# A change to a kernel

A Trainium2 kernel in Tile for eight cores. Each change is traced through the code before it is run; then its result is given, and at the end why.

## The inputs

From the reference program:

~~~python
D_MODEL = 1024
BATCH = 1
SEQ = 256
DEPTH = 2
N_MIXERS = 2
EPS = 1e-6
A_HEADS = 16
A_KV_HEADS = 4
A_HEAD_DIM = D_MODEL // A_HEADS
A_GROUP = A_HEADS // A_KV_HEADS
A_QKV_DIM = (A_HEADS + 2 * A_KV_HEADS) * A_HEAD_DIM
WINDOW = 128
ROPE_THETA = 10000.0
B_HEADS = 8
B_HEAD_DIM = D_MODEL // B_HEADS
B_KEY_DIM = B_HEADS * B_HEAD_DIM
B_IN_DIM = 4 * B_KEY_DIM + 2 * B_HEADS
CONV_WIDTH = 4
CHUNK = 64
D_FF = 3584
N_EXPERTS = 8
TOP_K = 2
kernel_name = "hybrid_swa_sink_gdn_moe"
_drawn_inputs = setup_float32
def setup_float32(seed: int = 0) -> dict:
    key = jax.random.key(0)
    ks = iter(jax.random.split(key, 32))
    n_a = (DEPTH + 1) // 2
    n_b = DEPTH // 2
    def normal(shape, scale):
        return jax.random.normal(next(ks), shape, jnp.float32) * scale
    def gain(shape):
        return 1.0 + 0.02 * jax.random.normal(next(ks), shape, jnp.float32)
    x = jax.random.normal(next(ks), (BATCH, SEQ, D_MODEL), jnp.float32)
    dt = jnp.exp(jax.random.uniform(next(ks), (n_b, B_HEADS), jnp.float32, math.log(1e-3), math.log(1e-1)))
    dt_bias = dt + jnp.log(-jnp.expm1(-dt))
    a_log = jnp.log(jax.random.uniform(next(ks), (n_b, B_HEADS), jnp.float32, 1.0, 16.0))
    return {
        'x': x,
        'a_norm': gain((n_a, D_MODEL)),
        'a_w_qkv': normal((n_a, D_MODEL, A_QKV_DIM), D_MODEL ** -0.5),
        'a_b_qkv': normal((n_a, A_QKV_DIM), 0.02),
        'a_sinks': normal((n_a, A_HEADS), 1.0),
        'a_w_o': normal((n_a, A_HEADS * A_HEAD_DIM, D_MODEL), (A_HEADS * A_HEAD_DIM) ** -0.5),
        'f_norm': gain((n_a, D_MODEL)),
        'f_w_gate': normal((n_a, D_MODEL, D_FF), D_MODEL ** -0.5),
        'f_w_up': normal((n_a, D_MODEL, D_FF), D_MODEL ** -0.5),
        'f_w_down': normal((n_a, D_FF, D_MODEL), D_FF ** -0.5),
        'b_norm': gain((n_b, D_MODEL)),
        'b_w_in': normal((n_b, D_MODEL, B_IN_DIM), D_MODEL ** -0.5),
        'b_conv_w': normal((n_b, CONV_WIDTH, 3 * B_KEY_DIM), CONV_WIDTH ** -0.5),
        'b_a_log': a_log,
        'b_dt_bias': dt_bias,
        'b_o_norm': gain((n_b, B_HEAD_DIM)),
        'b_w_o': normal((n_b, B_KEY_DIM, D_MODEL), B_KEY_DIM ** -0.5),
        'm_norm': gain((n_b, D_MODEL)),
        'm_w_router': normal((n_b, D_MODEL, N_EXPERTS), D_MODEL ** -0.5),
        'm_w_gate': normal((n_b, N_EXPERTS, D_MODEL, D_FF), D_MODEL ** -0.5),
        'm_w_up': normal((n_b, N_EXPERTS, D_MODEL, D_FF), D_MODEL ** -0.5),
        'm_w_down': normal((n_b, N_EXPERTS, D_FF, D_MODEL), D_FF ** -0.5),
        'final_norm': gain((D_MODEL,)),
    }
def setup_float32(seed=0):
    import zlib
    import numpy as np
    out = dict(_drawn_inputs(seed))
    spreads = {}
    factors = {}
    for name, (base, spread) in spreads.items():
        noise = np.random.default_rng([zlib.crc32(name.encode()), seed]).standard_normal(out[name].shape)
        drawn = base * np.exp(spread * noise) if base else spread * noise
        out[name] = __import__('jax').numpy.asarray(drawn.astype(out[name].dtype))
    for name, factor in factors.items():
        out[name] = (out[name] * factor).astype(out[name].dtype)
    return out
def setup_inputs():
    return {k: jnp.asarray(v).astype(jnp.bfloat16) for k, v in setup_float32(0).items()}
~~~

## The kernel

This version passes the check below.

~~~python
import math
import numpy as np
import concourse.bass as bass
from concourse import mybir
from concourse.kernels.custom_comms.mesh import tile_mesh_allgather_device, tile_mesh_alltoall_device
G = [list(range(8))]
ALL = ("core_a", "core_b", "hbm")
BF = mybir.dt.bfloat16
F32 = mybir.dt.float32
H = mybir.dt.float16
ALU = mybir.AluOpType
AF = mybir.ActivationFunctionType
AX = mybir.AxisListType
EPS = 1e-6
NEG = -1e30
def input_shard_spec():
    return {
        "a_w_o": (None, None, ALL),
        "a_sinks": (None, ALL),
        "f_norm": (None, ALL),
        "f_w_gate": (None, None, ALL),
        "f_w_up": (None, None, ALL),
        "f_w_down": (None, ALL, None),
        "b_norm": (None, ALL),
        "b_a_log": (None, ALL),
        "b_dt_bias": (None, ALL),
        "b_w_o": (None, None, ALL),
        "m_w_router": (None, ALL, None),
        "m_w_gate": (None, ALL, None, None),
        "m_w_up": (None, ALL, None, None),
        "m_w_down": (None, ALL, None, None),
    }
def _consts():
    p = np.arange(128)
    ident = np.eye(128, dtype=np.float32)
    tri = (p[:, None] <= p[None, :]).astype(np.float32)
    stri = (p[:, None] < p[None, :]).astype(np.float32)
    def blk(n):
        return (p[:, None] // n == p[None, :] // n).astype(np.float32)
    upper = stri
    lower = stri.T
    u16 = -upper * blk(16)
    l16 = -lower * blk(16)
    offs = []
    for n in (32, 64, 128):
        m = blk(n) - blk(n // 2)
        offs += [upper * m, lower * m]
    mprev = np.where(p[None, :] > p[:, None], 0.0, NEG).astype(np.float32)
    mcur = np.where(p[None, :] <= p[:, None], 0.0, NEG).astype(np.float32)
    ones = np.ones((128, 128), np.float32)
    cb = np.stack([ident, stri, ones, mprev, mcur], 1)
    cf = np.stack([ident, tri, tri, upper, lower, u16, l16] + offs, 1)
    inv = 1.0 / (10000.0 ** (np.arange(0, 64, 2, dtype=np.float32) / 64))
    ang = np.arange(256, dtype=np.float32)[:, None] * inv[None, :]
    c, s = np.cos(ang), np.sin(ang)
    C = np.concatenate([c, c], 1).reshape(2, 128, 1, 64).repeat(3, 2).transpose(1, 0, 2, 3)
    S = np.concatenate([-s, s], 1).reshape(2, 128, 1, 64).repeat(3, 2).transpose(1, 0, 2, 3)
    rope = np.stack([C, S], 1).reshape(128, 2, 384).astype(np.float32)
    eye8 = np.eye(8, dtype=np.float32)[:, None, :].repeat(128, 1)
    return cb, cf, rope, eye8
class Arena:
    def __init__(self, pool):
        self.pool, self.placed, self.n, self.held = pool, [], 0, {}
    def reserve(self, key, nbytes, life):
        self.held[key] = self._place(nbytes, life)
    def __call__(self, shape, dt, name, life):
        size = int(np.prod(shape[1:])) * (4 if dt == F32 else 2)
        self.n += 1
        off = self.held.pop(name) if name in self.held else self._place(size, life)
        return self.pool.tile(list(shape), dt, name=f"{name}_{self.n}", offset=off)
    def _place(self, size, life):
        size = (size + 31) // 32 * 32
        a, b = life
        busy = sorted((o, o + z) for o, z, c, d in self.placed if not (d < a or c > b))
        off = 0
        for lo, hi in busy:
            if off + size <= lo:
                break
            off = max(off, hi)
        self.placed.append((off, size, a, b))
        return off
    @property
    def extent(self):
        return max(o + z for o, z, _, _ in self.placed)
def kernel(tc, ins, outs):
    nc = tc.nc
    out = outs[0]
    cb_np, cf_np, rope_np, eye_np = _consts()
    import ml_dtypes
    cb_d = nc.inline_tensor(cb_np.astype(ml_dtypes.bfloat16), name="cb_d")
    cf_d = nc.inline_tensor(cf_np, name="cf_d")
    rope_d = nc.inline_tensor(rope_np, name="rope_d")
    eye_d = nc.inline_tensor(eye_np, name="eye_d")
    pid = nc.partition_id()
    from contextlib import ExitStack
    with ExitStack() as st:
        A = Arena(st.enter_context(tc.sbuf_pool(name="arena", bufs=1)))
        ps = st.enter_context(tc.psum_pool(name="ps", bufs=1))
        def pmm():
            return ps.tile([128, 2, 256], F32, name="mm", tag="mm", bufs=4)
        def ptr(shape, dt):
            return ps.tile(shape, dt, name="tr", tag="tr", bufs=2)
        def psm(shape):
            return ps.tile(shape, F32, name="sm", tag="sm", bufs=2)
        MM = nc.tensor.matmul
        for nm in ("mg", "mu"):
            A.reserve(nm, 57344, (0, 9))
        for c in range(7):
            A.reserve(f"md{c}", 8192, (8, 10))
        A.reserve("he", 14336, (9, 10))
        x_sb = A([128, 2, 1024], BF, "x_sb", (0, 1))
        xv = ins["x"][0, :, :].rearrange("(t p) d -> p t d", p=128)
        nc.sync.dma_start(out=x_sb[:, 0, :], in_=xv[:, 0, :])
        nc.scalar.dma_start(out=x_sb[:, 1, :], in_=xv[:, 1, :])
        cb = A([128, 5, 128], BF, "cb", (0, 11))
        nc.sync.dma_start(out=cb[:], in_=cb_d[:, :, :])
        rows = A([32, 128], BF, "rows", (0, 1))
        nc.scalar.dma_start(out=rows[0:8, :], in_=ins["a_norm"][0, :].rearrange("(k p) -> k p", p=128))
        wq = A([128, 8, 256], BF, "wq", (0, 1))
        wv_ = ins["a_w_qkv"][0, :, :].rearrange("(k p) c -> p k c", p=128)
        nc.sync.dma_start(out=wq[:, :, 0:128], in_=wv_[:, :, bass.ds(pid * 128, 128)])
        kvoff = (pid // 2) * 64
        nc.sync.dma_start(out=wq[:, :, 128:192], in_=wv_[:, :, bass.ds(kvoff + 1024, 64)])
        nc.sync.dma_start(out=wq[:, :, 192:256], in_=wv_[:, :, bass.ds(kvoff + 1280, 64)])
        biasb = A([128, 256], BF, "biasb", (0, 1))
        bq = ins["a_b_qkv"]
        nc.scalar.dma_start(out=biasb[:, 0:128], in_=bq[0:1, bass.ds(pid * 128, 128)].broadcast_to([128, 128]))
        nc.scalar.dma_start(out=biasb[:, 128:192], in_=bq[0:1, bass.ds(kvoff + 1024, 64)].broadcast_to([128, 64]))
        nc.scalar.dma_start(out=biasb[:, 192:256], in_=bq[0:1, bass.ds(kvoff + 1280, 64)].broadcast_to([128, 64]))
        rope = A([128, 2, 384], F32, "rope", (0, 1))
        nc.sync.dma_start(out=rope[:], in_=rope_d[:, :, :])
        sinkb = A([128, 2], BF, "sinkb", (0, 1))
        nc.scalar.dma_start(out=sinkb[:], in_=ins["a_sinks"][0:1, :].broadcast_to([128, 2]))
        xo = A([128, 2, 128], BF, "xo", (0, 2))
        nc.scalar.dma_start(out=xo[:], in_=xv[:, :, bass.ds(pid * 128, 128)])
        wo = A([128, 8, 128], BF, "wo", (0, 2))
        nc.sync.dma_start(out=wo[:], in_=ins["a_w_o"][0, :, :].rearrange("(k p) c -> p k c", p=128))
        nc.scalar.dma_start(out=rows[8:16, :], in_=ins["m_norm"][0, :].rearrange("(k p) -> k p", p=128))
        nc.scalar.dma_start(out=rows[16:17, :], in_=ins["f_norm"][0:1, :])
        nc.scalar.dma_start(out=rows[17:18, :], in_=ins["b_norm"][0:1, :])
        nc.scalar.dma_start(out=rows[18:19, :], in_=ins["b_o_norm"][0:1, :])
        nc.scalar.dma_start(out=rows[19:20, :], in_=ins["m_norm"][0:1, bass.ds(pid * 128, 128)])
        for j in range(3):
            nc.scalar.dma_start(out=rows[20 + 4 * j:24 + 4 * j, :],
                                in_=ins["b_conv_w"][0, :, bass.ds(pid * 128 + j * 1024, 128)])
        cf = A([128, 13, 128], F32, "cf", (0, 6))
        nc.sync.dma_start(out=cf[:], in_=cf_d[:, :, :])
        oneh = A([128, 8], F32, "oneh", (0, 8))
        nc.scalar.dma_start(out=oneh[:], in_=eye_d[bass.ds(pid, 1), :, :].rearrange("a p e -> (a p) e"))
        alog = A([128, 2], BF, "alog", (0, 6))
        nc.scalar.dma_start(out=alog[:, 0:1], in_=ins["b_a_log"][0:1, :].broadcast_to([128, 1]))
        nc.scalar.dma_start(out=alog[:, 1:2], in_=ins["b_dt_bias"][0:1, :].broadcast_to([128, 1]))
        fnb = A([128, 128], BF, "fnb", (0, 11))
        nc.scalar.dma_start(out=fnb[:], in_=ins["final_norm"][bass.ds(pid * 128, 128)].unsqueeze(0).broadcast_to([128, 128]))
        wr = A([128, 8], BF, "wr", (0, 7))
        nc.scalar.dma_start(out=wr[:], in_=ins["m_w_router"][0, :, :])
        ch = A([128, 128], H, "ch", (0, 11))
        nc.vector.tensor_copy(ch[:], cb[:, 0, :])
        identh = ch[:]
        identb, strib, onesb = cb[:, 0, :], cb[:, 1, :], cb[:, 2, :]
        identf, trif, causf, upf, lof = (cf[:, i, :] for i in range(5))
        wg = A([128, 8, 448], BF, "wg", (0, 3))
        nc.sync.dma_start(out=wg[:], in_=ins["f_w_gate"][0, :, :].rearrange("(k p) c -> p k c", p=128))
        wu = A([128, 8, 448], BF, "wu", (0, 3))
        nc.sync.dma_start(out=wu[:], in_=ins["f_w_up"][0, :, :].rearrange("(k p) c -> p k c", p=128))
        wd = A([112, 4, 1024], BF, "wd", (0, 3))
        nc.sync.dma_start(out=wd[:], in_=ins["f_w_down"][0, :, :].rearrange("(j p) c -> p j c", p=112))
        win = A([128, 8, 4, 128], BF, "win", (0, 5))
        wiv = ins["b_w_in"][0, :, :].rearrange("(k p) c -> p k c", p=128)
        for j in range(4):
            nc.sync.dma_start(out=win[:, :, j, :], in_=wiv[:, :, bass.ds(pid * 128 + j * 1024, 128)])
        wba = A([128, 8, 16], BF, "wba", (0, 5))
        nc.sync.dma_start(out=wba[:], in_=wiv[:, :, 4096:4112])
        wob = A([128, 8, 128], BF, "wob", (0, 7))
        nc.sync.dma_start(out=wob[:], in_=ins["b_w_o"][0, :, :].rearrange("(k p) c -> p k c", p=128))
        eps = A([128, 1], F32, "eps", (0, 11))
        nc.vector.memset(eps[:], EPS)
        lnq = A([128, 1], F32, "lnq", (0, 11))
        nc.vector.memset(lnq[:], math.log(128 ** -0.5))
        iot = A([128, 256], F32, "iot", (0, 8))
        nc.gpsimd.iota(iot[:], pattern=[[1, 256]], base=0, channel_multiplier=0, allow_small_or_imprecise_dtypes=True)
        onef = A([128, 1], F32, "onef", (0, 11))
        nc.vector.memset(onef[:], 1.0)
        mg = A([128, 8, 3584], BF, "mg", (0, 9))
        mu = A([128, 8, 3584], BF, "mu", (0, 9))
        mgv = ins["m_w_gate"][0, 0, :, :].rearrange("(k p) c -> p k c", p=128)
        muv = ins["m_w_up"][0, 0, :, :].rearrange("(k p) c -> p k c", p=128)
        mdv = ins["m_w_down"][0, 0, :, :].rearrange("(j p) c -> p j c", p=128)
        for c in range(7):
            sl = slice(c * 512, (c + 1) * 512)
            nc.sync.dma_start(out=mg[:, :, sl], in_=mgv[:, :, sl])
            nc.sync.dma_start(out=mu[:, :, sl], in_=muv[:, :, sl])
        rp = ptr([128, 32], BF)
        nc.tensor.transpose(rp[:], rows[:], identb[0:32, 0:32])
        cols = A([128, 32], F32, "cols", (0, 11))
        nc.vector.tensor_copy(cols[:], rp[:])
        def rstd_of(ss, n, name, ph, shape=(128, 2)):
            lt = A(list(shape), F32, name + "l", ph)
            nc.scalar.activation(lt[:], ss, AF.Ln, bias=eps[:], scale=1.0 / n)
            rt = A(list(shape), F32, name + "r", ph)
            nc.scalar.activation(rt[:], lt[:], AF.Exp, scale=-0.5)
            return rt
        ssx = A([128, 2], F32, "ssx", (1, 1))
        junk = A([128, 1024], BF, "junk", (0, 11))
        for t in range(2):
            nc.scalar.activation(junk[:], x_sb[:, t, :], AF.Square, accum_out=ssx[:, t:t + 1])
        rx = rstd_of(ssx[:], 1024, "rx", (1, 1))
        xT = A([128, 8, 256], H, "xT", (1, 1))
        for k in range(8):
            tp = ptr([128, 256], BF)
            for t in range(2):
                nc.tensor.transpose(tp[:, t * 128:(t + 1) * 128], x_sb[:, t, k * 128:(k + 1) * 128], identb)
            nc.vector.tensor_scalar(xT[:, k, :], tp[:], cols[:, k:k + 1], None, ALU.mult)
        qp = pmm()
        qkv = A([128, 2, 256], F32, "qkv", (1, 1))
        for t in range(2):
            for k in range(8):
                MM(qp[:, t, :], xT[:, k, t * 128:(t + 1) * 128], wq[:, k, :], start=(k == 0), stop=(k == 7))
            nc.vector.scalar_tensor_tensor(qkv[:, t, :], qp[:, t, :], rx[:, t:t + 1], biasb[:], ALU.mult, ALU.add)
        q6 = qkv[:, :, 0:192].rearrange("p t (h f) -> p t h f", f=64)
        r1 = A([128, 2, 192], F32, "r1", (1, 1))
        r2 = A([128, 2, 192], F32, "r2", (1, 1))
        C = rope[:, 0, :].rearrange("p (t c) -> p t c", t=2)
        S = rope[:, 1, :].rearrange("p (t c) -> p t c", t=2)
        nc.vector.tensor_tensor(r1[:], qkv[:, :, 0:192], C, ALU.mult)
        for t in range(2):
            src = qkv[:, t, 0:192].rearrange("p (h f) -> p h f", f=64)
            dst = r2[:, t, :].rearrange("p (h f) -> p h f", f=64)
            sv = S[:, t, :].rearrange("p (h f) -> p h f", f=64)
            nc.gpsimd.tensor_tensor(dst[:, :, 0:32], src[:, :, 32:64], sv[:, :, 0:32], ALU.mult)
            nc.gpsimd.tensor_tensor(dst[:, :, 32:64], src[:, :, 0:32], sv[:, :, 32:64], ALU.mult)
        qk = A([128, 2, 192], H, "qk", (1, 1))
        nc.vector.tensor_tensor(qk[:], r1[:], r2[:], ALU.add)
        v_sb = A([128, 2, 64], H, "v_sb", (1, 1))
        nc.scalar.copy(v_sb[:], qkv[:, :, 192:256])
        qT = A([128, 256], H, "qT", (1, 1))
        kT = A([128, 256], H, "kT", (1, 1))
        tq = ptr([128, 2, 256], H)
        for t in range(2):
            ts = slice(t * 128, (t + 1) * 128)
            nc.tensor.transpose(tq[:, 0, ts], qk[:, t, 0:128], identh)
            nc.tensor.transpose(tq[0:64, 1, ts], qk[:, t, 128:192], identh)
            nc.tensor.transpose(tq[64:128, 1, ts], qk[:, t, 128:192], identh)
        nc.vector.tensor_copy(qT[:], tq[:, 0, :])
        nc.scalar.copy(kT[:], tq[:, 1, :])
        nsink = A([128, 2], F32, "nsink", (1, 1))
        nc.vector.tensor_scalar(nsink[:], sinkb[:], -1.0, None, ALU.mult)
        op_ = pmm()
        for b in range(2):
            nk = 128 * (b + 1)
            qs = slice(b * 128, (b + 1) * 128)
            sp = [pmm(), pmm()]
            mx = A([128, 2], F32, "mx", (1, 1))
            den = A([128, 4], F32, "den", (1, 1))
            for h in range(2):
                hs = slice(h * 64, (h + 1) * 64)
                MM(sp[h][:, 0, 0:nk], qT[hs, qs], kT[hs, 0:nk], start=True, stop=False)
                if b == 1:
                    MM(sp[h][:, 0, 0:256], identb, cb[:, 3:5, :].rearrange("p a b -> p (a b)"), start=False, stop=True)
                else:
                    MM(sp[h][:, 0, 0:128], identb, cb[:, 4, :], start=False, stop=True)
                nc.vector.tensor_reduce(mx[:, h:h + 1], sp[h][:, 0, 0:nk], AX.X, ALU.max)
                nc.vector.tensor_scalar(mx[:, h:h + 1], mx[:, h:h + 1], -0.125, nsink[:, h:h + 1], ALU.mult, ALU.min)
                pr = A([128, 256], H, "pr", (1, 1))
                nc.scalar.activation(pr[:, 0:nk], sp[h][:, 0, 0:nk], AF.Exp, bias=mx[:, h:h + 1], scale=0.125, accum_out=den[:, h:h + 1])
                nc.scalar.activation(den[:, 2 + h:3 + h], sinkb[:, h:h + 1], AF.Exp, bias=mx[:, h:h + 1], scale=1.0)
                nc.vector.tensor_tensor(den[:, h:h + 1], den[:, h:h + 1], den[:, 2 + h:3 + h], ALU.add)
                nc.vector.reciprocal(den[:, h:h + 1], den[:, h:h + 1])
                nc.vector.tensor_scalar(pr[:, 0:nk], pr[:, 0:nk], den[:, h:h + 1], None, ALU.mult)
                tp = ptr([128, 256], H)
                pT = A([128, 256], H, "pT", (1, 1))
                for c in range(b + 1):
                    nc.tensor.transpose(tp[:, c * 128:(c + 1) * 128], pr[:, c * 128:(c + 1) * 128], identh)
                nc.vector.tensor_copy(pT[:, 0:nk], tp[:, 0:nk])
                for c in range(b + 1):
                    MM(op_[hs, 0, qs], v_sb[:, c, :], pT[:, c * 128:(c + 1) * 128], start=(c == 0), stop=(c == b))
        oT = A([128, 256], H, "oT", (1, 2))
        nc.vector.tensor_copy(oT[:], op_[:, 0, :])
        oall = A([128, 8, 256], H, "oall", (1, 2))
        tile_mesh_allgather_device(tc, oall[:], oT[:], "R P F -> S P R F", replica_groups=G)
        hp = pmm()
        for k in range(8):
            MM(hp[:, 0, :], wo[:, k, :], oall[:, k, :], start=(k == 0), stop=False)
        for t in range(2):
            MM(hp[:, 0, t * 128:(t + 1) * 128], xo[:, t, :], identb, start=False, stop=(t == 1))
        def emit_h(src, name, ncol, ph):
            msgf = A([128, 130], F32, name + "msg", ph)
            msg = msgf[:].bitcast(H)
            nc.scalar.activation(msg[:, 0:256], src, AF.Copy, scale=cols[:, ncol:ncol + 1])
            sq = A([128, 256], F32, name + "sq", ph)
            nc.vector.tensor_tensor(sq[:], src, src, ALU.mult)
            sp = psm([128, 2])
            for t in range(2):
                MM(sp[:, t:t + 1], sq[:, t * 128:(t + 1) * 128], onef[:], start=True, stop=True)
            nc.vector.tensor_copy(msgf[:, 128:130], sp[:])
            gaf = A([128, 8, 130], F32, name + "ga", ph)
            ga = gaf[:].bitcast(H)
            tile_mesh_allgather_device(tc, gaf[:], msgf[:], "R P F -> S P R F", replica_groups=G)
            ssum = A([128, 2], F32, name + "ss", ph)
            nc.vector.tensor_reduce(ssum[:], gaf[:, :, 128:130].rearrange("p s t -> p t s"), AX.X, ALU.add)
            rc = rstd_of(ssum[:], 1024, name, ph)
            bp = psm([128, 256])
            for t in range(2):
                MM(bp[:, t * 128:(t + 1) * 128], rc[:, t:t + 1].broadcast_to([128, 128]), identf, start=True, stop=True)
            rb = A([128, 256], F32, name + "rb", ph)
            nc.vector.tensor_copy(rb[:], bp[:])
            return ga, rc, rb
        h1 = A([128, 256], F32, "h1", (2, 4))
        nc.vector.tensor_copy(h1[:], hp[:, 0, :])
        ga, rc, rb = emit_h(h1[:], "e1", 16, (2, 3))
        hid = A([112, 4, 256], H, "hid", (3, 3))
        for j in range(4):
            gp = pmm()
            js = slice(j * 112, (j + 1) * 112)
            for w_, i in ((wg, 0), (wu, 1)):
                for k in range(8):
                    MM(gp[0:112, i, :], w_[:, k, js], ga[:, k, 0:256], start=(k == 0), stop=(k == 7))
            t1 = A([112, 2, 256], F32, "t1", (3, 3))
            nc.vector.tensor_tensor(t1[:], gp[0:112, :, :], rb[0:112, :].unsqueeze(1).broadcast_to([112, 2, 256]), ALU.mult)
            sg = A([112, 256], F32, "sg", (3, 3))
            nc.scalar.activation(sg[:], t1[:, 0, :], AF.Silu)
            nc.vector.tensor_tensor(hid[:, j, :], sg[:], t1[:, 1, :], ALU.mult)
        snd = A([128, 8, 256], H, "snd", (3, 4))
        for s2 in range(4):
            dp = pmm()
            for i in range(2):
                s = s2 * 2 + i
                for j in range(4):
                    MM(dp[:, i, :], wd[:, j, s * 128:(s + 1) * 128], hid[:, j, :], start=(j == 0), stop=(j == 3))
            if s2 % 2:
                nc.scalar.copy(snd[:, 2 * s2:2 * s2 + 2, :], dp[:])
            else:
                nc.vector.tensor_copy(snd[:, 2 * s2:2 * s2 + 2, :], dp[:])
        rec = A([128, 8, 256], H, "rec", (3, 4))
        tile_mesh_alltoall_device(tc, rec[:], snd[:], "R P S F -> S P R F", replica_groups=G)
        rp2 = pmm()
        for s in range(8):
            MM(rp2[:, 0, :], identh, rec[:, s, :], start=(s == 0), stop=(s == 7))
        h2 = A([128, 256], F32, "h2", (4, 7))
        nc.vector.tensor_tensor(h2[:], rp2[:, 0, :], h1[:], ALU.add)
        ga, rc, rb = emit_h(h2[:], "e2", 17, (4, 6))
        h2t = A([128, 2, 128], F32, "h2t", (4, 7))
        tp2 = ptr([128, 2, 128], F32)
        for t in range(2):
            nc.tensor.transpose(tp2[:, t, :], h2[:, t * 128:(t + 1) * 128], identf)
        nc.vector.tensor_copy(h2t[:], tp2[:])
        cv = A([128, 3, 260], F32, "cv", (5, 6))
        nc.vector.memset(cv[:, :, 0:4], 0.0)
        z = A([128, 256], F32, "z", (5, 6))
        pab = psm([128, 2, 16])
        for t in range(2):
            for k in range(8):
                MM(pab[:, t, :], ga[:, k, t * 128:(t + 1) * 128], wba[:, k, :], start=(k == 0), stop=(k == 7))
        for j in (1, 0, 2, 3):
            pp = pmm()
            for k in range(8):
                MM(pp[:, 0, :], win[:, k, j, :], ga[:, k, 0:256], start=(k == 0), stop=(k == 7))
            dst = cv[:, j, 4:260] if j < 3 else z[:]
            nc.vector.tensor_tensor(dst, pp[:, 0, :], rb[:], ALU.mult)
        bsel = A([128, 2, 16], F32, "bsel", (5, 6))
        gb = A([128, 2, 2], F32, "gb", (5, 6))
        nc.vector.tensor_tensor(bsel[:].rearrange("p t (c e) -> p (t c) e", e=8), pab[:].rearrange("p t (c e) -> p (t c) e", e=8),
                                oneh[:].unsqueeze(1).broadcast_to([128, 4, 8]), ALU.mult)
        nc.vector.tensor_reduce(gb[:].rearrange("p t c -> p (t c)"), bsel[:].rearrange("p t (c e) -> p (t c) e", e=8), AX.X, ALU.add)
        nc.vector.tensor_tensor(gb[:], gb[:], rc[:].unsqueeze(2).broadcast_to([128, 2, 2]), ALU.mult)
        bet = A([128, 2], F32, "bet", (5, 6))
        nc.scalar.activation(bet[:], gb[:, :, 0], AF.Exp, scale=-1.0)
        nc.vector.tensor_scalar(bet[:], bet[:], 1.0, None, ALU.add)
        nc.vector.reciprocal(bet[:], bet[:])
        af = A([128, 2], F32, "af", (5, 6))
        nc.vector.tensor_copy(af[:], alog[:])
        ea = A([128, 1], F32, "ea", (5, 6))
        nc.scalar.activation(ea[:], af[:, 0:1], AF.Exp)
        xa = A([128, 2], F32, "xa", (5, 6))
        nc.vector.tensor_scalar(xa[:], gb[:, :, 1], af[:, 1:2], None, ALU.add)
        xb = A([128, 2], F32, "xb", (5, 6))
        nc.vector.tensor_scalar(xb[:], xa[:], -1.0, None, ALU.mult)
        nc.vector.tensor_tensor(xb[:], xb[:], xa[:], ALU.min)
        nc.scalar.activation(xb[:], xb[:], AF.Exp)
        nc.scalar.activation(xb[:], xb[:], AF.Ln, bias=1.0)
        nc.vector.scalar_tensor_tensor(xa[:], xa[:], 0.0, xb[:], ALU.max, ALU.add)
        gcol = A([128, 2], F32, "gcol", (5, 6))
        nc.vector.tensor_scalar(gcol[:], xa[:], ea[:], -1.0, ALU.mult, ALU.mult)
        pgc = psm([128, 4])
        MM(pgc[:, 0:2], trif, gcol[:], start=True, stop=True)
        MM(pgc[:, 2:4], onef[:].broadcast_to([128, 128]), gcol[:], start=True, stop=True)
        gc = A([128, 4], F32, "gc", (5, 6))
        nc.vector.tensor_copy(gc[:], pgc[:])
        pgb = pmm()
        for t in range(2):
            ts = slice(t * 128, (t + 1) * 128)
            MM(pgb[:, 0, ts], gcol[:, t:t + 1].broadcast_to([128, 128]), trif, start=True, stop=True)
            MM(pgb[:, 1, ts], bet[:, t:t + 1].broadcast_to([128, 128]), identf, start=True, stop=True)
        gbb = A([128, 2, 256], F32, "gbb", (5, 6))
        nc.vector.tensor_copy(gbb[:], pgb[:])
        egb = A([128, 256], F32, "egb", (5, 6))
        nc.scalar.activation(egb[:], gbb[:, 0, :], AF.Exp)
        ecol = A([128, 4], F32, "ecol", (5, 6))
        nc.scalar.activation(ecol[:, 0:2], gc[:, 0:2], AF.Exp)
        nc.vector.tensor_tensor(ecol[:, 0:2], ecol[:, 0:2], bet[:], ALU.mult)
        nc.vector.tensor_tensor(ecol[:, 2:4], gc[:, 2:4], gc[:, 0:2], ALU.subtract)
        nc.scalar.activation(ecol[:, 2:4], ecol[:, 2:4], AF.Exp)
        ck = A([128, 3, 256], F32, "ck", (5, 6))
        for j in (1, 0, 2):
            wcol = 20 + 4 * j
            nc.vector.tensor_scalar(ck[:, j, :], cv[:, j, 1:257], cols[:, wcol:wcol + 1], None, ALU.mult)
            for w_ in range(1, 4):
                nc.vector.scalar_tensor_tensor(ck[:, j, :], cv[:, j, 1 + w_:257 + w_], cols[:, wcol + w_:wcol + w_ + 1], ck[:, j, :], ALU.mult, ALU.add)
            sgm = A([128, 256], F32, "sgm", (5, 6))
            nc.scalar.activation(sgm[:], ck[:, j, :], AF.Exp, scale=-1.0)
            nc.vector.tensor_scalar(sgm[:], sgm[:], 1.0, None, ALU.add)
            nc.vector.reciprocal(sgm[:], sgm[:])
            nc.vector.tensor_tensor(ck[:, j, :], ck[:, j, :], sgm[:], ALU.mult)
        sqk = A([128, 2, 256], BF, "sqk", (5, 6))
        nc.vector.tensor_tensor(sqk[:], ck[:, 0:2, :], ck[:, 0:2, :], ALU.mult)
        pn = pmm()
        MM(pn[:].rearrange("p a b -> p (a b)"), onesb, sqk[:].rearrange("p a b -> p (a b)"), start=True, stop=True)
        rn = A([128, 2, 256], F32, "rn", (5, 6))
        nc.scalar.activation(rn[:], pn[:], AF.Ln, bias=eps[:])
        nc.scalar.activation(rn[:, 0, :], rn[:, 0, :], AF.Exp, scale=-0.5, bias=lnq[:])
        nc.scalar.activation(rn[:, 1, :], rn[:, 1, :], AF.Exp, scale=-0.5)
        qkn = A([128, 2, 256], H, "qkn", (5, 6))
        nc.vector.tensor_tensor(qkn[:], ck[:, 0:2, :], rn[:], ALU.mult)
        qe = A([128, 256], H, "qe", (5, 6))
        nc.vector.tensor_tensor(qe[:], qkn[:, 0, :], egb[:], ALU.mult)
        vb = A([128, 256], H, "vb", (5, 6))
        nc.scalar.copy(vb[:], ck[:, 2, :])
        def mask_exp(name, src_row, col, maskt):
            d = A([128, 128], F32, name, (5, 6))
            nc.vector.tensor_scalar(d[:], src_row, col, 0.0, ALU.subtract, ALU.min)
            nc.scalar.activation(d[:], d[:], AF.Exp)
            return d
        Ys, At = [], []
        vtok, ktok = [], []
        for c in range(2):
            cs = slice(c * 128, (c + 1) * 128)
            tv = ptr([128, 2, 128], H)
            nc.tensor.transpose(tv[:, 0, :], vb[:, cs], identh)
            vt = A([128, 128], F32, f"vt{c}", (5, 6))
            nc.vector.tensor_scalar(vt[:], tv[:, 0, :], bet[:, c:c + 1], None, ALU.mult)
            vtok.append(vt)
            if c == 0:
                nc.tensor.transpose(tv[:, 1, :], qkn[:, 1, cs], identh)
                kt = A([128, 128], H, "kt0", (5, 6))
                nc.vector.tensor_scalar(kt[:], tv[:, 1, :], ecol[:, 2:3], None, ALU.mult)
                ktok.append(kt)
            gp = pmm()
            MM(gp[:, 0, 0:128], qkn[:, 1, cs], qkn[:, 1, cs], start=True, stop=True)
            MM(gp[:, 0, 128:256], qkn[:, 1, cs], qkn[:, 0, cs], start=True, stop=True)
            du = mask_exp(f"du{c}", gbb[:, 0, cs], gc[:, c:c + 1], None)
            dl = A([128, 128], F32, f"dl{c}", (5, 6))
            nc.vector.tensor_scalar(dl[:], gbb[:, 0, cs], gc[:, c:c + 1], 0.0, ALU.subtract, ALU.max)
            nc.scalar.activation(dl[:], dl[:], AF.Exp, scale=-1.0)
            at = A([128, 128], H, f"at{c}", (5, 6))
            tmp = A([128, 128], F32, f"tmp{c}", (5, 6))
            nc.vector.tensor_tensor(tmp[:], du[:], causf, ALU.mult)
            nc.vector.tensor_tensor(at[:], tmp[:], gp[:, 0, 128:256], ALU.mult)
            At.append(at)
            U = A([128, 128], F32, f"U{c}", (5, 6))
            nc.vector.tensor_tensor(tmp[:], du[:], gbb[:, 1, cs], ALU.mult)
            nc.vector.tensor_tensor(U[:], tmp[:], gp[:, 0, 0:128], ALU.mult)
            L = A([128, 128], F32, f"L{c}", (5, 6))
            nc.vector.scalar_tensor_tensor(L[:], gp[:, 0, 0:128], bet[:, c:c + 1], dl[:], ALU.mult, ALU.mult)
            def b16(name, src, mi):
                t_ = A([128, 128], H, f"{name}{c}", (5, 6))
                nc.vector.tensor_tensor(t_[:], src, cf[:, mi, :], ALU.mult)
                return t_
            Pu, Pl = b16("Pu", U[:], 5), b16("Pl", L[:], 6)
            offU = [b16(f"oU{i}", U[:], 7 + 2 * i) for i in range(3)]
            offL = [b16(f"oL{i}", L[:], 8 + 2 * i) for i in range(3)]
            Xl = A([128, 128], H, f"X{c}_0", (5, 6))
            Yu = A([128, 128], H, f"Y{c}_0", (5, 6))
            nc.vector.tensor_tensor(Xl[:], Pl[:], identf, ALU.add)
            nc.vector.tensor_tensor(Yu[:], Pu[:], identf, ALU.add)
            for lvl in range(3):
                p2 = pmm()
                MM(p2[:, 0, 0:128], Pl[:], Pu[:], start=True, stop=True)
                MM(p2[:, 0, 128:256], Pu[:], Pl[:], start=True, stop=True)
                Pu = A([128, 128], H, f"Pu{c}_{lvl}", (5, 6))
                Pl = A([128, 128], H, f"Pl{c}_{lvl}", (5, 6))
                nc.vector.tensor_copy(Pu[:], p2[:, 0, 0:128])
                nc.vector.tensor_copy(Pl[:], p2[:, 0, 128:256])
                x2 = pmm()
                MM(x2[:, 0, 0:128], Pu[:], Xl[:], start=True, stop=True)
                MM(x2[:, 0, 128:256], Pl[:], Yu[:], start=True, stop=True)
                Xn = A([128, 128], H, f"X{c}_{lvl + 1}", (5, 6))
                Yn = A([128, 128], H, f"Y{c}_{lvl + 1}", (5, 6))
                nc.vector.tensor_tensor(Xn[:], x2[:, 0, 0:128], Xl[:], ALU.add)
                nc.vector.tensor_tensor(Yn[:], x2[:, 0, 128:256], Yu[:], ALU.add)
                Xl, Yu = Xn, Yn
            for lvl in range(3):
                zp = pmm()
                MM(zp[:, 0, 0:128], offU[lvl][:], Xl[:], start=True, stop=True)
                Z = A([128, 128], H, f"Z{c}_{lvl}", (5, 6))
                nc.vector.tensor_copy(Z[:], zp[:, 0, 0:128])
                x2 = pmm()
                MM(x2[:, 0, 128:256], Z[:], Yu[:], start=True, stop=True)
                Yn = A([128, 128], H, f"Ym{c}_{lvl}", (5, 6))
                if lvl < 2:
                    MM(x2[:, 0, 0:128], Yu[:], Z[:], start=True, stop=True)
                    Xn = A([128, 128], H, f"Xm{c}_{lvl}", (5, 6))
                    nc.vector.tensor_tensor(Xn[:], Xl[:], x2[:, 0, 0:128], ALU.subtract)
                    Xl = Xn
                nc.vector.tensor_tensor(Yn[:], Yu[:], x2[:, 0, 128:256], ALU.subtract)
                Yu = Yn
            Ys.append(Yu)
        oTp = pmm()
        R0 = A([128, 128], H, "R0", (5, 6))
        nc.vector.tensor_copy(R0[:], vtok[0][:])
        up = pmm()
        MM(up[:, 0, 0:128], Ys[0][:], R0[:], start=True, stop=True)
        u0 = A([128, 128], H, "u0", (5, 6))
        nc.vector.tensor_copy(u0[:], up[:, 0, 0:128])
        MM(oTp[:, 0, 0:128], u0[:], At[0][:], start=True, stop=True)
        MM(up[:, 0, 128:256], ktok[0][:], u0[:], start=True, stop=True)
        S1 = A([128, 128], H, "S1", (5, 6))
        nc.vector.tensor_copy(S1[:], up[:, 0, 128:256])
        up2 = pmm()
        MM(up2[:, 0, 0:128], qkn[:, 1, 128:256], S1[:], start=True, stop=True)
        R1 = A([128, 128], H, "R1", (5, 6))
        tmpR = A([128, 128], F32, "tmpR", (5, 6))
        nc.vector.tensor_scalar(tmpR[:], up2[:, 0, 0:128], ecol[:, 1:2], None, ALU.mult)
        nc.vector.tensor_tensor(R1[:], vtok[1][:], tmpR[:], ALU.subtract)
        MM(up2[:, 0, 128:256], Ys[1][:], R1[:], start=True, stop=True)
        u1 = A([128, 128], H, "u1", (5, 6))
        nc.vector.tensor_copy(u1[:], up2[:, 0, 128:256])
        MM(oTp[:, 0, 128:256], S1[:], qe[:, 128:256], start=True, stop=False)
        MM(oTp[:, 0, 128:256], u1[:], At[1][:], start=False, stop=True)
        og = A([128, 256], F32, "og", (5, 6))
        nc.vector.tensor_copy(og[:], oTp[:, 0, :])
        osq = A([128, 256], BF, "osq", (5, 6))
        nc.vector.tensor_tensor(osq[:], og[:], og[:], ALU.mult)
        pn2 = pmm()
        MM(pn2[:, 0, :], onesb, osq[:], start=True, stop=True)
        ro = A([128, 256], F32, "ro", (5, 6))
        nc.scalar.activation(ro[:], pn2[:, 0, :], AF.Ln, bias=eps[:], scale=1.0 / 128)
        nc.scalar.activation(ro[:], ro[:], AF.Exp, scale=-0.5)
        zs = A([128, 256], F32, "zs", (5, 6))
        nc.scalar.activation(zs[:], z[:], AF.Exp, scale=-1.0)
        nc.vector.tensor_scalar(zs[:], zs[:], 1.0, None, ALU.add)
        nc.vector.reciprocal(zs[:], zs[:])
        nc.vector.scalar_tensor_tensor(zs[:], zs[:], cols[:, 18:19], z[:], ALU.mult, ALU.mult)
        nc.vector.tensor_tensor(ro[:], ro[:], zs[:], ALU.mult)
        ob = A([128, 256], H, "ob", (6, 7))
        nc.vector.tensor_tensor(ob[:], og[:], ro[:], ALU.mult)
        oball = A([128, 8, 256], H, "oball", (6, 7))
        tile_mesh_allgather_device(tc, oball[:], ob[:], "R P F -> S P R F", replica_groups=G)
        h3p = pmm()
        for k in range(8):
            MM(h3p[:, 0, :], wob[:, k, :], oball[:, k, :], start=(k == 0), stop=(k == 7))
        h3T = A([128, 256], F32, "h3T", (7, 7))
        nc.vector.tensor_tensor(h3T[:], h3p[:, 0, :], h2[:], ALU.add)
        h3tp = pmm()
        for t in range(2):
            for k in range(8):
                MM(h3tp[:, 0, t * 128:(t + 1) * 128], oball[:, k, t * 128:(t + 1) * 128], wob[:, k, :], start=(k == 0), stop=(k == 7))
        h3 = A([128, 256], F32, "h3", (7, 11))
        nc.vector.tensor_tensor(h3[:], h3tp[:, 0, :], h2t[:].rearrange("p t d -> p (t d)"), ALU.add)
        msg3 = A([128, 146], F32, "msg3", (7, 8))
        nc.scalar.copy(msg3[:, 0:128].bitcast(H), h3[:])
        wrf = A([128, 8], F32, "wrf", (0, 7))
        nc.vector.tensor_scalar(wrf[:], wr[:], cols[:, 19:20], None, ALU.mult)
        sq3 = A([128, 256], F32, "sq3", (7, 7))
        nc.vector.tensor_tensor(sq3[:], h3T[:], h3T[:], ALU.mult)
        lp = psm([128, 2, 9])
        for t in range(2):
            ts = slice(t * 128, (t + 1) * 128)
            MM(lp[:, t, 0:8], h3T[:, ts], wrf[:], start=True, stop=True)
            MM(lp[:, t, 8:9], sq3[:, ts], onef[:], start=True, stop=True)
        nc.vector.tensor_copy(msg3[:, 128:146], lp[:].rearrange("p t c -> p (t c)"))
        hxf = A([128, 8, 146], F32, "hx", (7, 8))
        hx = hxf[:].bitcast(H)
        tile_mesh_allgather_device(tc, hxf[:], msg3[:], "R P F -> S P R F", replica_groups=G)
        md = []
        for c in range(7):
            md.append(A([128, 4, 1024], BF, f"md{c}", (8, 10)))
            nc.sync.dma_start(out=md[c][:], in_=mdv[:, c * 4:(c + 1) * 4, :])
        lg = A([128, 2, 9], F32, "lg", (8, 8))
        nc.vector.tensor_reduce(lg[:].rearrange("p t c -> p (t c)"), hxf[:, :, 128:146].rearrange("p s c -> p c s"), AX.X, ALU.add)
        r3 = rstd_of(lg[:, :, 8], 1024, "r3", (8, 8))
        lgs = A([128, 2, 8], F32, "lgs", (8, 8))
        nc.vector.tensor_tensor(lgs[:], lg[:, :, 0:8], r3[:].unsqueeze(2).broadcast_to([128, 2, 8]), ALU.mult)
        top = A([128, 2, 8], F32, "top", (8, 8))
        for t in range(2):
            nc.vector.max(top[:, t, :], lgs[:, t, :])
        own = A([128, 2], F32, "own", (8, 8))
        lsel = A([128, 2, 8], F32, "lsel", (8, 8))
        nc.vector.tensor_tensor(lsel[:], lgs[:], oneh[:].unsqueeze(1).broadcast_to([128, 2, 8]), ALU.mult)
        nc.vector.tensor_reduce(own[:], lsel[:], AX.X, ALU.add)
        msk = A([128, 2], F32, "msk", (8, 8))
        nc.vector.tensor_tensor(msk[:], own[:], top[:, :, 1], ALU.is_ge)
        mskb = A([128, 2], BF, "mskb", (8, 8))
        nc.vector.tensor_copy(mskb[:], msk[:])
        e2 = A([128, 2, 2], F32, "e2", (8, 8))
        nc.vector.tensor_tensor(e2[:, 0, :], own[:], top[:, :, 0], ALU.subtract)
        nc.vector.tensor_tensor(e2[:, 1, :], top[:, :, 1], top[:, :, 0], ALU.subtract)
        nc.scalar.activation(e2[:], e2[:], AF.Exp)
        cw = A([128, 2], F32, "cw", (8, 8))
        nc.vector.tensor_scalar(e2[:, 1, :], e2[:, 1, :], 1.0, None, ALU.add)
        nc.vector.reciprocal(e2[:, 1, :], e2[:, 1, :])
        nc.vector.tensor_tensor(cw[:], e2[:, 0, :], e2[:, 1, :], ALU.mult)
        nc.vector.tensor_tensor(cw[:], cw[:], msk[:], ALU.mult)
        mr = A([128, 2], F32, "mr", (8, 8))
        nc.vector.tensor_tensor(mr[:], msk[:], r3[:], ALU.mult)
        pp_ = psm([128, 2])
        MM(pp_[:, 0:1], strib, mskb[:, 0:1], start=True, stop=True)
        MM(pp_[:, 1:2], strib, mskb[:, 1:2], start=True, stop=False)
        MM(pp_[:, 1:2], onesb, mskb[:, 0:1], start=False, stop=True)
        pos = A([128, 2], F32, "pos", (8, 8))
        nc.vector.tensor_copy(pos[:], pp_[:])
        sel = A([128, 2, 256], H, "sel", (8, 8))
        selc = A([128, 2, 256], H, "selc", (8, 8))
        for t in range(2):
            nc.vector.tensor_scalar(sel[:, t, :], iot[:], pos[:, t:t + 1], mr[:, t:t + 1], ALU.is_equal, ALU.mult)
            nc.vector.tensor_scalar(selc[:, t, :], iot[:], pos[:, t:t + 1], cw[:, t:t + 1], ALU.is_equal, ALU.mult)
        selT = A([128, 2, 256], H, "selT", (8, 11))
        for s in range(2):
            tp = ptr([128, 256], H)
            for t in range(2):
                nc.tensor.transpose(tp[:, t * 128:(t + 1) * 128], selc[:, t, s * 128:(s + 1) * 128], identh)
            nc.vector.tensor_copy(selT[:, s, :], tp[:])
        xg = A([128, 8, 256], H, "xg", (8, 9))
        for k in range(8):
            gp = pmm()
            for t in range(2):
                MM(gp[:, 0, :], hx[:, k, t * 128:(t + 1) * 128], sel[:, t, :], start=(t == 0), stop=(t == 1))
            nc.vector.tensor_scalar(xg[:, k, :], gp[:, 0, :], cols[:, 8 + k:9 + k], None, ALU.mult)
        sge = [A([128, 256], F32, "sge", (9, 9)) for _ in range(3)]
        he = A([128, 28, 256], H, "he", (9, 10))
        for j in range(28):
            gp = pmm()
            js = slice(j * 128, (j + 1) * 128)
            for w_, i in ((mg, 0), (mu, 1)):
                for k in range(8):
                    MM(gp[:, i, :], w_[:, k, js], xg[:, k, :], start=(k == 0), stop=(k == 7))
            sg = sge[j % 3]
            nc.scalar.activation(sg[:], gp[:, 0, :], AF.Silu)
            nc.vector.tensor_tensor(he[:, j, :], sg[:], gp[:, 1, :], ALU.mult)
        yT = A([128, 8, 256], H, "yT", (10, 11))
        for half in range(2):
            dps = [pmm(), pmm()]
            for c in range(7):
                mdt = md[c]
                for s in range(4):
                    for jj in range(4):
                        j = c * 4 + jj
                        MM(dps[s // 2][:, s % 2, :], mdt[:, jj, half * 512 + s * 128:half * 512 + (s + 1) * 128], he[:, j, :],
                           start=(j == 0 and s % 2 == 0), stop=(j == 27), skip_group_check=True)
            for i in range(2):
                nc.vector.tensor_copy(yT[:, half * 4 + 2 * i:half * 4 + 2 * i + 2, :], dps[i][:])
        y = A([128, 2, 1024], H, "y", (11, 11))
        for s in range(2):
            for k2 in range(4):
                tp = ptr([128, 256], H)
                for i in range(2):
                    nc.tensor.transpose(tp[:, i * 128:(i + 1) * 128], yT[:, 2 * k2 + i, s * 128:(s + 1) * 128], identh)
                nc.vector.tensor_copy(y[:, s, k2 * 256:(k2 + 1) * 256], tp[:])
        snd2 = A([128, 8, 256], H, "snd2", (11, 11))
        for t in range(2):
            for hf in range(2):
                dp = pmm()
                for s in range(2):
                    MM(dp[:].rearrange("p a b -> p (a b)"), selT[:, s, t * 128:(t + 1) * 128], y[:, s, hf * 512:(hf + 1) * 512], start=(s == 0), stop=(s == 1))
                nc.vector.tensor_copy(snd2[:, hf * 4:(hf + 1) * 4, t * 128:(t + 1) * 128],
                                      dp[:].rearrange("p a (b d) -> p (a b) d", d=128))
        rec2 = A([128, 8, 256], H, "rec2", (11, 11))
        tile_mesh_alltoall_device(tc, rec2[:], snd2[:], "R P S F -> S P R F", replica_groups=G)
        fp = pmm()
        for s in range(8):
            MM(fp[:, 0, :], identh, rec2[:, s, :], start=(s == 0), stop=(s == 7))
        h4 = A([128, 256], F32, "h4", (11, 11))
        nc.vector.tensor_tensor(h4[:], fp[:, 0, :], h3[:], ALU.add)
        msg4 = A([128, 130], F32, "msg4", (11, 11))
        ss4 = A([128, 2], F32, "ss4", (11, 11))
        for t in range(2):
            nc.scalar.activation(junk[:, 0:128], h4[:, t * 128:(t + 1) * 128], AF.Square, accum_out=ss4[:, t:t + 1])
        nc.vector.tensor_copy(msg4[:, 128:130], ss4[:])
        nc.vector.tensor_tensor(msg4[:, 0:128].bitcast(H).rearrange("p (t d) -> p t d", t=2), h4[:].rearrange("p (t d) -> p t d", t=2),
                                fnb[:].unsqueeze(1).broadcast_to([128, 2, 128]), ALU.mult)
        finf = A([128, 8, 130], F32, "fin", (11, 11))
        fin = finf[:].bitcast(H)
        tile_mesh_allgather_device(tc, finf[:], msg4[:], "R P F -> S P R F", replica_groups=G)
        ss5 = A([128, 2], F32, "ss5", (11, 11))
        nc.vector.tensor_reduce(ss5[:], finf[:, :, 128:130].rearrange("p s t -> p t s"), AX.X, ALU.add)
        r5 = rstd_of(ss5[:], 1024, "r5", (11, 11))
        ot = A([128, 2, 1024], BF, "ot", (11, 11))
        ov = out[0, :, :].rearrange("(t p) d -> p t d", p=128)
        for t in range(2):
            nc.vector.tensor_scalar(ot[:, t, :].rearrange("p (s d) -> p s d", d=128), fin[:, :, t * 128:(t + 1) * 128], r5[:, t:t + 1], None, ALU.mult)
            (nc.sync if t == 0 else nc.scalar).dma_start(out=ov[:, t, :], in_=ot[:, t, :])
        assert A.extent <= 205 * 1024, A.extent
~~~

## The check

Each version is built for the chip and then run in the instruction-level simulator with its race detector on. The run must end, and the outputs must be finite and agree with the reference within bounds. A version can fail by a data race, a semaphore race, a deadlock, NaN or inf, wrong values, a read of memory that it has not written, or a refusal by the build. The simulator fills memory that was never written with NaN and refuses most reads of bytes that still belong to an earlier tile. Tile gives a tile its slot at its first write; tiles of one tag take their slots in the order in which the code first writes them, while other ready work may be reordered; a deadlock over slots is found when the kernel is built. The race detector takes semaphore waits and drains, with what follows from them, as order. Queue order serves between TensorE's matmuls and transposes, except in the row-tile case below; on another engine it does not order a compute instruction's write after an earlier compute instruction's read, whatever the distance. It also counts as data races, when nothing orders them, two engines on one PSUM bank and 32-partition quadrant, reads included; two matmuls from different row tiles of one tiling mode into one bank and quadrant; and two Pool instructions in which different Q7 cores both read or both write the same 16 partitions, the cores being counted from each operand's start partition. A wait on an engine's compute instruction covers its earlier compute instructions. Most reads of SBUF or PSUM bytes last written under another tensor's name are refused, padding included.

## Change 1, to the kernel above

~~~diff
--- before.py
+++ after.py
@@ -186,10 +186,17 @@
         mgv = ins["m_w_gate"][0, 0, :, :].rearrange("(k p) c -> p k c", p=128)
         muv = ins["m_w_up"][0, 0, :, :].rearrange("(k p) c -> p k c", p=128)
         mdv = ins["m_w_down"][0, 0, :, :].rearrange("(j p) c -> p j c", p=128)
+        stream = []
         for c in range(7):
             sl = slice(c * 512, (c + 1) * 512)
-            nc.sync.dma_start(out=mg[:, :, sl], in_=mgv[:, :, sl])
-            nc.sync.dma_start(out=mu[:, :, sl], in_=muv[:, :, sl])
+            stream.append((mg[:, :, sl], mgv[:, :, sl]))
+            stream.append((mu[:, :, sl], muv[:, :, sl]))
+        def pump(after, n):
+            for _ in range(min(n, len(stream))):
+                dst, src = stream.pop(0)
+                d = nc.sync.dma_start(out=dst, in_=src)
+                tc.add_manual_dep(d.ins, after.ins.name,
+                                  mybir.DependencyInfo(mybir.DependencyClass.Sync, mybir.DependencyReason.DATA), reason="pace")
         rp = ptr([128, 32], BF)
         nc.tensor.transpose(rp[:], rows[:], identb[0:32, 0:32])
         cols = A([128, 32], F32, "cols", (0, 11))
@@ -319,7 +326,9 @@
             nc.vector.tensor_tensor(t1[:], gp[0:112, :, :], rb[0:112, :].unsqueeze(1).broadcast_to([112, 2, 256]), ALU.mult)
             sg = A([112, 256], F32, "sg", (3, 3))
             nc.scalar.activation(sg[:], t1[:, 0, :], AF.Silu)
-            nc.vector.tensor_tensor(hid[:, j, :], sg[:], t1[:, 1, :], ALU.mult)
+            m_ = nc.vector.tensor_tensor(hid[:, j, :], sg[:], t1[:, 1, :], ALU.mult)
+            if j < 3:
+                pump(m_, 1)
         snd = A([128, 8, 256], H, "snd", (3, 4))
         for s2 in range(4):
             dp = pmm()
@@ -356,7 +365,8 @@
             for k in range(8):
                 MM(pp[:, 0, :], win[:, k, j, :], ga[:, k, 0:256], start=(k == 0), stop=(k == 7))
             dst = cv[:, j, 4:260] if j < 3 else z[:]
-            nc.vector.tensor_tensor(dst, pp[:, 0, :], rb[:], ALU.mult)
+            m_ = nc.vector.tensor_tensor(dst, pp[:, 0, :], rb[:], ALU.mult)
+            pump(m_, 3)
         bsel = A([128, 2, 16], F32, "bsel", (5, 6))
         gb = A([128, 2, 2], F32, "gb", (5, 6))
         nc.vector.tensor_tensor(bsel[:].rearrange("p t (c e) -> p (t c) e", e=8), pab[:].rearrange("p t (c e) -> p (t c) e", e=8),
@@ -574,9 +584,10 @@
         md = []
         for c in range(7):
             md.append(A([128, 4, 1024], BF, f"md{c}", (8, 10)))
-            nc.sync.dma_start(out=md[c][:], in_=mdv[:, c * 4:(c + 1) * 4, :])
+            stream.append((md[c][:], mdv[:, c * 4:(c + 1) * 4, :]))
         lg = A([128, 2, 9], F32, "lg", (8, 8))
-        nc.vector.tensor_reduce(lg[:].rearrange("p t c -> p (t c)"), hxf[:, :, 128:146].rearrange("p s c -> p c s"), AX.X, ALU.add)
+        m_ = nc.vector.tensor_reduce(lg[:].rearrange("p t c -> p (t c)"), hxf[:, :, 128:146].rearrange("p s c -> p c s"), AX.X, ALU.add)
+        pump(m_, 99)
         r3 = rstd_of(lg[:, :, 8], 1024, "r3", (8, 8))
         lgs = A([128, 2, 8], F32, "lgs", (8, 8))
         nc.vector.tensor_tensor(lgs[:], lg[:, :, 0:8], r3[:].unsqueeze(2).broadcast_to([128, 2, 8]), ALU.mult)
@@ -606,9 +617,21 @@
         MM(pp_[:, 0:1], strib, mskb[:, 0:1], start=True, stop=True)
         MM(pp_[:, 1:2], strib, mskb[:, 1:2], start=True, stop=False)
         MM(pp_[:, 1:2], onesb, mskb[:, 0:1], start=False, stop=True)
+        cnt = psm([128, 1])
+        for t in range(2):
+            MM(cnt[:], onesb, mskb[:, t:t + 1], start=(t == 0), stop=(t == 1))
+        cnti = A([128, 1], mybir.dt.int32, "cnti", (8, 9))
+        nc.vector.tensor_scalar(cnti[:], cnt[:], 1.0, None, ALU.max)
+        shp = {}
+        for eng in (nc.tensor, nc.scalar, nc.vector):
+            n_ = eng.value_load(cnti[0:1, 0:1], min_val=1, max_val=256)
+            shp[eng] = eng.shape_register(0)
+            eng.move_shape([shp[eng]], [((1, n_),)])
+        def dyn(eng, ap):
+            return ap.shape_from_register(shp[eng])
         pos = A([128, 2], F32, "pos", (8, 8))
         nc.vector.tensor_copy(pos[:], pp_[:])
-        sel = A([128, 2, 256], H, "sel", (8, 8))
+        sel = A([128, 2, 256], BF, "sel", (8, 8))
         selc = A([128, 2, 256], H, "selc", (8, 8))
         for t in range(2):
             nc.vector.tensor_scalar(sel[:, t, :], iot[:], pos[:, t:t + 1], mr[:, t:t + 1], ALU.is_equal, ALU.mult)
@@ -619,24 +642,30 @@
             for t in range(2):
                 nc.tensor.transpose(tp[:, t * 128:(t + 1) * 128], selc[:, t, s * 128:(s + 1) * 128], identh)
             nc.vector.tensor_copy(selT[:, s, :], tp[:])
-        xg = A([128, 8, 256], H, "xg", (8, 9))
+        xg = A([128, 8, 256], BF, "xg", (8, 9))
         for k in range(8):
             gp = pmm()
             for t in range(2):
-                MM(gp[:, 0, :], hx[:, k, t * 128:(t + 1) * 128], sel[:, t, :], start=(t == 0), stop=(t == 1))
-            nc.vector.tensor_scalar(xg[:, k, :], gp[:, 0, :], cols[:, 8 + k:9 + k], None, ALU.mult)
+                MM(dyn(nc.tensor, gp[:, 0, :]), hx[:, k, t * 128:(t + 1) * 128], dyn(nc.tensor, sel[:, t, :]), start=(t == 0), stop=(t == 1))
+            nc.vector.tensor_scalar(dyn(nc.vector, xg[:, k, :]), dyn(nc.vector, gp[:, 0, :]), cols[:, 8 + k:9 + k], None, ALU.mult)
         sge = [A([128, 256], F32, "sge", (9, 9)) for _ in range(3)]
-        he = A([128, 28, 256], H, "he", (9, 10))
+        for sg in sge:
+            nc.gpsimd.memset(sg[:], 0.0)
+        he = A([128, 28, 256], BF, "he", (9, 10))
+        gps = [pmm() for _ in range(3)]
+        for g_ in gps:
+            nc.vector.memset(g_[:, 1, :], 0.0)
         for j in range(28):
-            gp = pmm()
+            gp = gps[j % 3]
             js = slice(j * 128, (j + 1) * 128)
             for w_, i in ((mg, 0), (mu, 1)):
                 for k in range(8):
-                    MM(gp[:, i, :], w_[:, k, js], xg[:, k, :], start=(k == 0), stop=(k == 7))
+                    MM(dyn(nc.tensor, gp[:, i, :]), w_[:, k, js], dyn(nc.tensor, xg[:, k, :]), start=(k == 0), stop=(k == 7))
             sg = sge[j % 3]
-            nc.scalar.activation(sg[:], gp[:, 0, :], AF.Silu)
+            nc.scalar.activation(dyn(nc.scalar, sg[:]), dyn(nc.scalar, gp[:, 0, :]), AF.Silu)
             nc.vector.tensor_tensor(he[:, j, :], sg[:], gp[:, 1, :], ALU.mult)
         yT = A([128, 8, 256], H, "yT", (10, 11))
+        nc.gpsimd.memset(yT[:], 0.0)
         for half in range(2):
             dps = [pmm(), pmm()]
             for c in range(7):
@@ -644,10 +673,10 @@
                 for s in range(4):
                     for jj in range(4):
                         j = c * 4 + jj
-                        MM(dps[s // 2][:, s % 2, :], mdt[:, jj, half * 512 + s * 128:half * 512 + (s + 1) * 128], he[:, j, :],
+                        MM(dyn(nc.tensor, dps[s // 2][:, s % 2, :]), mdt[:, jj, half * 512 + s * 128:half * 512 + (s + 1) * 128], dyn(nc.tensor, he[:, j, :]),
                            start=(j == 0 and s % 2 == 0), stop=(j == 27), skip_group_check=True)
-            for i in range(2):
-                nc.vector.tensor_copy(yT[:, half * 4 + 2 * i:half * 4 + 2 * i + 2, :], dps[i][:])
+            for i in range(4):
+                nc.vector.tensor_copy(dyn(nc.vector, yT[:, half * 4 + i, :]), dyn(nc.vector, dps[i // 2][:, i % 2, :]))
         y = A([128, 2, 1024], H, "y", (11, 11))
         for s in range(2):
             for k2 in range(4):
~~~

### Trace

**Step 1. Hunks in order.**
- The `mg`/`mu` loads (14 DMAs on the sync queue) become entries of `stream`. `pump` issues them with a Sync edge.
- `pump(m_, 1)` is called in the FFN loop for j = 0, 1, 2.
- `pump(m_, 3)` is called four times in the `win` loop.
- The seven `md` loads join `stream`, and `pump(m_, 99)` follows the `lg` reduce.
- New `cnt` (tag `sm`), `cnti` (int32, SBUF), three `value_load`s and three shape registers. `sel` becomes BF.
- `xg` becomes BF. The gather matmuls and the `xg` write take a run-time column count n.
- `sge` tiles get a Pool memset, `he` becomes BF, and three `gps` tiles replace the per-trip `gp`, with row 1 zeroed. Expert matmuls and Silu are dynamic.
- `yT` gets a Pool memset. The `dps` matmuls and four copies are dynamic.

**Step 2. Does every weight piece get loaded before its reader?** `stream` starts as mg0, mu0, ..., mg6, mu6: 14 entries. FFN trips j = 0, 1, 2 pop mg0, mu0, mg1, leaving 11. The `win` loop pops 3, 3, 3, and its last trip pops `min(3, 2)` = 2, leaving 0. Then 7 `md` entries are appended and `min(99, 7)` issues all of them. The first reader of `mg` is trip j = 0 of the expert loop, far below. `md` is read after that. Every slice of 512 columns has its writer traced ahead of its reader.

**Step 3. Which way does the manual edge point?** `tc.add_manual_dep(d.ins, after.ins.name, ...)` names the new DMA first and the earlier vector instruction second. If the vector instruction were made to wait for the DMA, only a delay would follow for `mg`, since that DMA needs nothing from the instruction except through SP order. The intended reading, DMA waits for `after`, puts a later instruction behind an earlier one in code order. Neither direction closes a cycle by itself: the `mg` DMA reads DRAM and writes bytes reserved for life (0, 9). For `md`, the destination may reuse bytes of tiles ending by phase 7, which have readers before `lg`. Each paced DMA's manual edge needs only a local vector instruction already traced before it.

**Step 4. Do the arena bytes still fit their lives?** `md` keeps (8, 10), and the tile call still comes at phase 8. `cnti` is sized by `4 if dt == F32 else 2`, so int32 counts as 2 bytes while the tile needs 4. Is that an overlap? `_place` rounds to 32, so the 4 bytes are inside the reservation. BF and H both take 2 bytes, so `he` remains 28·256·2 = 14336, equal to its reservation. Growth is 32 bytes.

**Step 5. PSUM slots of tag `sm`.** Order of first writes: `lp`, `pp_`, `cnt`, with two slots. `pp_` takes the slot not held by `lp`, and `cnt` takes `lp`'s slot, which is free after the copy into `msg3`. `pos` reads `pp_` after `cnt` is written, and nothing that `cnt` needs waits for `pos`. The tag is not used again, so no cycle. `cnt` has its own bank, so its `start=True` clears no bits of `pp_`.

**Step 6. The count.** `cnt` sums `onesb.T @ mskb` over t = 0, 1, so each partition holds the selected-token total as an exact integer. `ALU.max` with 1.0 gives 1..256, converted to int32, inside `min_val=1, max_val=256`. Each engine loads from `cnti[0:1, 0:1]`, written by the vector instruction just above. `move_shape` sets `(1, n_)`: step 1, count n. Every dynamic operand is a 128-partition row of 256 contiguous elements, so this shape fits each. Whether the scheduler keeps `move_shape` ahead of its users is builder behaviour that is not printed.

**Step 7. Does n drop a selected token?** `pos` counts selected tokens before the current one: tokens of t = 1 add all of t = 0 through `onesb`. Selected positions are exactly 0..n−1. An unselected token may have `pos` = n, but `mr` and `cw` are 0 there. Take n = 64: columns 64..255 of the old `xg` were zero, and the new code leaves them unwritten. `xg` is read only through `dyn(nc.tensor, xg[:, k, :])`, so 0..63 only.

**Step 8. Expert loop, n = 64.** Is `gp[:, 1, :]`, read in full, defined in columns 64..255? Before the loop, `nc.vector.memset(g_[:, 1, :], 0.0)` writes 256 columns of each of three banks. In trip 0, `start` on row 0 clears the bits of the whole bank; the Trainium skill's PSUM page says that bytes of the region not written keep their data. The second `start`, on row 1, clears bits again and overwrites columns 0..63. Row 0's group has already stopped, so nothing is lost. Columns 64..255 remain 0. `sg` is zeroed in full, and Silu overwrites 0..63. The product is 0·0 beyond, hence finite. Row 0 is read by ScalarE in 0..63 only, so its unwritten tail is not touched.
Trip 3 reuses `gps[0]`: PE writes wait for trip 0's ACT and DVE reads by tile dependency, with whole-bank tracking. Trip 27 uses `gps[0]` the same way. ACT and DVE reads of one bank within a trip are separated through `sg`.

**Step 9. Slots of tag `mm`.** Four slots. The three memsets take slots as the `xg` gather tiles release; each release depends on an earlier vector instruction. During the 28 trips nothing else asks for `mm`. `dps[0]` can take the fourth slot and `dps[1]` waits for a `gps` tile, whose last accesses precede it. No holder waits on a later tile.

**Step 10. Down projection.** `start=(j == 0 and s % 2 == 0)`: s = 0 clears bank bits and writes 64 columns. s = 1, j = 0 finds its bits clear and overwrites, then j = 1.. adds. s = 2 clears the other bank. Trip c = 6 adds j = 24..27. Copies read columns 0..63 of each row. `he` is BF, written in full, and read 0..63.

**Step 11. `yT` tail.** The later transposes read all 256 columns. `nc.gpsimd.memset(yT[:], 0.0)` writes them all, and the vector copies overwrite 0..63, ordered after the memset as a write on the same tile. Rows of `y` from 64 up are zero, and `selT` is zero there too. Pool memsets all start at partition 0, so each Q7 core keeps its own partitions. No Pool operand is in PSUM.

**Step 12. Precision and dtypes.** `sel` in BF rounds `mr` by at most about 0.2 per cent, and `xg` and `he` round likewise. These rounding errors are small against values whose inputs are bf16, and routing is settled from float32 before them. Matmuls pair fp16 `hx` with BF `sel`, both 16-bit. The matmuls' PSUM writes are float32.

**Step 13. Weighing.** No concrete fault was found. The riskiest new access is the full read of `gp[:, 1, :]` beyond n; `nc.vector.memset(g_[:, 1, :], 0.0)` closes it together with the rule that `start` clears bits and not data. What remains open is builder treatment of shape registers, and the bf16 tolerance, in that order. The forecast is a pass.

Verdict before the run: it passes the check (chance of passing: 77 in 100).

### Result

The version passed the check.

## Why change 1 passed

A near version read memory that it had not written, or went out of bounds:

~~~text
concourse.bass_interp.WorkerFailure: Worker process crashed during simulation: 1 (exit code 1), 2 (exit code 1), 3 (exit code 1), 4 (exit code 1), 5 (exit code 1), 6 (exit code 1), 7 (exit code 1), 8 (exit code 1)
Worker 1 raised RuntimeError: Attempt to read data for psum tensor mm_1196 (id: 91) accessed memory that's potentially conflicting with
- mm_712 (line 100, id: 43)
(The other workers' errors are in this exception's `raised`, and on stderr.)
~~~

From that version to this one:

~~~diff
--- before.py
+++ after.py
@@ -653,6 +653,9 @@
             nc.gpsimd.memset(sg[:], 0.0)
         he = A([128, 28, 256], BF, "he", (9, 10))
+        gps = [pmm() for _ in range(3)]
+        for g_ in gps:
+            nc.vector.memset(g_[:, 1, :], 0.0)
         for j in range(28):
-            gp = pmm()
+            gp = gps[j % 3]
             js = slice(j * 128, (j + 1) * 128)
             for w_, i in ((mg, 0), (mu, 1)):
~~~

The easiest place to break is `nc.vector.tensor_tensor(he[:, j, :], sg[:], gp[:, 1, :], ALU.mult)`. It reads all 256 columns of row 1, while the matmuls write only the n columns that `dyn(nc.tensor, gp[:, i, :])` allows.

The near version took a fresh `gp = pmm()` in each trip and had no memset. Its run stopped on a read of `mm_1196` that met bytes of `mm_712`, an earlier tile of the same PSUM pool. The message names no instruction, but this multiply is the only full-width read of an `mm` tile whose writes were narrowed to n: the gather's write of `xg`, the Silu and the `dps` copies all read through `dyn`. `sg` already had its memset there.

In this version three tiles are taken once, and `nc.vector.memset(g_[:, 1, :], 0.0)` writes the whole of row 1 under each name. `gps[j % 3]` then reuses them, so no later trip brings a new tile with an unwritten tail.

The deciding rules are two. The check states that most reads of bytes still belonging to an earlier tile are refused, and the message shows such a read refused. The Trainium skill's PSUM page states that `first_mm` clears bits, not data, so the zeros outside the n written columns survive both `start` matmuls. Row 0 is read only through `dyn(nc.scalar, gp[:, 0, :])`. The zeros meet the zeroed tail of `sg`, and later matmuls read `he` only to n.

The trace in hindsight. One number is false: step 12 bounds the rounding of `mr` in BF at about 0.2 per cent, but bfloat16 keeps 8 significant bits, so rounding to nearest can be off by up to 2^-8, about 0.4 per cent. The verdict does not turn on it. Step 8 decided it: it asked whether `gp[:, 1, :]` is defined beyond n and closed that with the memset line and the rule that `start` keeps data. The near version's message supports that choice of riskiest access.

Recounted: 14 loads are queued, 3 leave in the FFN loop, then 3, 3, 3 and 2; 28·256·2 is 14336; trip 27 falls on `gps[0]`.

Two places rested on unprinted builder behaviour: the direction of the manual edge in step 3, and the order of `move_shape` before its users in step 6. The pass shows that neither broke this build in the simulator, and that the bf16 rounding of step 12 stays within the bounds. It does not show which way the edge points, since by step 3 neither direction closes a cycle. A run on a chip was not made.

To carry over. When a loop's writes are narrowed to a run-time count, find each reader that still takes the full width and check that the tail was written under the same tile name. A tile allocated afresh in each trip needs that write in every trip; one kept across trips needs it once, if later writers leave the tail alone.
